# A change to a kernel

A Trainium2 kernel in raw Bass. Each change is traced through the code before it is run; then its result is given, and at the end why.

## The inputs

From the reference program:

~~~python
D_MODEL = 1024
BATCH = 1
SEQ = 512
DEPTH = 2
DEC_BATCH = 8
DEC_SEQ = 8
PAST_LEN = 4096
PAGE_SIZE = 128
N_META = 16
RET_HEADS = 4
RET_DK = 256
RET_DV = 512
RET_QK = RET_HEADS * RET_DK
RET_V = RET_HEADS * RET_DV
CHUNK = 128
ROPE_BASE = 10000.0
LRU_WIDTH = 1536
LRU_BLOCKS = 16
LRU_BLOCK = LRU_WIDTH // LRU_BLOCKS
CONV_W = 4
LRU_C = 8.0
EPS = 1e-6
SPLIT_IDX = (RET_QK,
             2 * RET_QK,
             2 * RET_QK + RET_V,
             2 * RET_QK + 2 * RET_V,
             2 * RET_QK + 2 * RET_V + LRU_WIDTH,
             2 * RET_QK + 2 * RET_V + 2 * LRU_WIDTH,
             2 * RET_QK + 2 * RET_V + 2 * LRU_WIDTH + D_MODEL)
IN_COLS = 2 * RET_QK + 2 * RET_V + 2 * LRU_WIDTH + 2 * D_MODEL
kernel_name = "hybrid_retention_rglru_meta_step"
_drawn_inputs = setup_inputs
def setup_inputs(seed: int = 0) -> dict:
    key = jax.random.key(seed)
    ks = jax.random.split(key, 24)
    f32 = jnp.float32
    a0 = jax.random.uniform(ks[12], (DEPTH, LRU_WIDTH), f32, 0.9, 0.999)
    return {
        "x_prompt": jax.random.normal(ks[0], (BATCH, SEQ, D_MODEL), f32),
        "x_sample": jax.random.normal(ks[1], (DEC_BATCH, DEC_SEQ, D_MODEL), f32),
        "state_ret": 0.3 * jax.random.normal(ks[2], (DEPTH, DEC_BATCH, RET_HEADS, RET_DK, RET_DV), f32),
        "state_conv": jax.random.normal(ks[3], (DEPTH, DEC_BATCH, CONV_W - 1, LRU_WIDTH), f32),
        "state_rglru": 0.5 * jax.random.normal(ks[4], (DEPTH, DEC_BATCH, LRU_WIDTH), f32),
        "meta_tokens": jax.random.normal(ks[5], (N_META, D_MODEL), f32),
        "ln_gain": 1.0 + 0.02 * jax.random.normal(ks[6], (DEPTH, D_MODEL), f32),
        "w_in": jax.random.normal(ks[7], (DEPTH, D_MODEL, IN_COLS), f32) * D_MODEL ** -0.5,
        "conv_w": jax.random.normal(ks[8], (DEPTH, CONV_W, LRU_WIDTH), f32) * CONV_W ** -0.5,
        "conv_b": 0.01 * jax.random.normal(ks[9], (DEPTH, LRU_WIDTH), f32),
        "w_r": jax.random.normal(ks[10], (DEPTH, LRU_BLOCKS, LRU_BLOCK, LRU_BLOCK), f32) * LRU_BLOCK ** -0.5,
        "b_r": 0.01 * jax.random.normal(ks[11], (DEPTH, LRU_WIDTH), f32),
        "w_i": jax.random.normal(ks[13], (DEPTH, LRU_BLOCKS, LRU_BLOCK, LRU_BLOCK), f32) * LRU_BLOCK ** -0.5,
        "b_i": 0.01 * jax.random.normal(ks[14], (DEPTH, LRU_WIDTH), f32),
        "lru_lambda": jnp.log(a0) - jnp.log1p(-a0),
        "gn_gain": 1.0 + 0.02 * jax.random.normal(ks[15], (DEPTH, RET_V), f32),
        "w_a": jax.random.normal(ks[16], (DEPTH, RET_V, D_MODEL), f32) * RET_V ** -0.5,
        "w_b": jax.random.normal(ks[17], (DEPTH, LRU_WIDTH, D_MODEL), f32) * LRU_WIDTH ** -0.5,
        "w_o": jax.random.normal(ks[18], (DEPTH, D_MODEL, D_MODEL), f32) * D_MODEL ** -0.5,
        "final_gain": 1.0 + 0.02 * jax.random.normal(ks[19], (D_MODEL,), f32),
    }
def setup_inputs(seed=0):
    import zlib
    import numpy as np
    out = dict(_drawn_inputs(seed))
    spreads = {}
    factors = {'b_r': 23.056, 'b_i': 8.0, 'gn_gain': 6.314, 'final_gain': 8.029}
    for name, (base, spread) in spreads.items():
        noise = np.random.default_rng([zlib.crc32(name.encode()), seed]).standard_normal(out[name].shape)
        drawn = base * np.exp(spread * noise) if base else spread * noise
        out[name] = __import__('jax').numpy.asarray(drawn.astype(out[name].dtype))
    for name, factor in factors.items():
        out[name] = (out[name] * factor).astype(out[name].dtype)
    return out
~~~

## The kernel

This version passes the check below. Parts that the changes do not touch are left out, as marked.

~~~python
import concourse.bass as bass
from concourse import mybir
from contextlib import ExitStack
import numpy as np
D_MODEL, DEPTH, SEQ, N_META = 1024, 2, 512, 16
DEC_BATCH, DEC_SEQ, PAST_LEN = 8, 8, 4096
HEADS, DK, DV = 4, 256, 512
LRU, LRU_BLOCK, CONV_W, LRU_C = 1536, 96, 4, 8.0
EPS, ROPE_BASE = 1e-6, 10000.0
P = 128
TP = N_META + SEQ
TS = DEC_BATCH * DEC_SEQ
T = TP + TS
HALF = T // 2
# ... lines 15 to 18 left out
TB = 5
TAIL = T - 4 * P
TAILP = TP - 4 * P
# ... lines 22 to 35 stand in the diff
C_D4 = 2 * T
C_KD = C_D4 + HEADS * TAIL
C_GQ = C_KD + HEADS * TB
C_GK = C_GQ + HEADS * DEC_SEQ
C_G8 = C_GK + HEADS * DEC_SEQ
C_ID = C_G8 + HEADS
C_ONE = C_ID + P
C_EPS = C_ONE + P
C_W = C_EPS + 1
# ... lines 45 to 85 left out
class Phase:
    def __init__(self, before, passes, units, jobs):
# ... lines 88 to 99 left out
        assert done == units and len(jobs) % RING == 0 and units % RING == 0
        self.after = (self.job0 + passes * len(jobs), self.unit0 + passes * units, self.full0 + passes * full)
# ... lines 102 to 120 stand in the diff
    l = []
# ... lines 122 to 132 left out
    at = (0, 0, 0)
# ... lines 134 to 136 left out
        at = out[name].after
# ... lines 138 to 140 left out
def trunk(nc, x_in, w_units, gate_w, packs, final_gain, consts, decay, state_ret,
# ... lines 142 to 144 left out
    MUL, ADD, SUB = ALU.mult, ALU.add, ALU.subtract
    ds = bass.ds
    ctx = ExitStack()
    with ctx:
# ... lines 149 to 161 left out
        cst = keep("cst", [P, C_W])
        dec = keep("dec", [P, TP])
        lp = keep("lp", [P, L_W])
        fgain = keep("fgain", [P, KT])
        gn_half = keep("gn_half", [P, HEADS * 4])
# ... lines 167 to 175 left out
        region = (top[0] + 31) // 32 * 32
        def place(plan, start):
            at, out = start, {}
            for name, shape, dt in plan:
                at = (at + 31) // 32 * 32
# ... lines 181 to 184 left out
        R = place([("qk", [P, 4, T], f32), ("qk_hi", [P, 4, T], f32r), ("vo", [P, TB * 512], f32),
                   ("vtok_lo", [P, TB, DV], f32r), ("vtok_hi", [P, TB, DV], f32r),
# ... lines 187 to 193 stand in the diff
        qk_lo = alias("qk_lo", R["qk"][0], [P, 4, T], f32r)
        ktok_lo = alias("ktok_lo", R["ktok"][0], [P, TB, DK], f32r)
        sc_lo = alias("sc_lo", R["sc"][0], [P, SC_W], f32r)
        oa = alias("oa", R["qk"][0], [P, 4, T])
# ... lines 198 to 201 left out
        ks_src = alias("ks_src", R["sc"][0], [P, 16, ROWS], f32r)
        vs_src = alias("vs_src", R["sc_hi"][0], [P, 4, DEC_BATCH, ROWS], f32r)
        v_t = vo[:, 0:4 * T].rearrange("p (c t) -> p c t", c=4)
        o_tok = vo[:, :].rearrange("p (j e) -> p j e", j=TB)
# ... lines 206 to 223 left out
        cos, sin = cst[:, C_COS:C_COS + T], cst[:, C_SIN:C_SIN + T]
        ident, ones = cst[:, C_ID:C_ID + P], cst[:, C_ONE:C_ONE + P]
        x_scr = nc.dram_tensor("x_scr", [DEPTH + 1, P, KT * T], f32, kind="Internal").ap()
# ... lines 227 to 232 stand in the diff
        unit_hi, unit_lo, unit_done = sem("unit_hi"), sem("unit_lo"), sem("unit_done")
        psum_full = sem("psum_full")
        bank_free = [sem(f"bank_free{i}") for i in range(RING)]
        const_in, x_ready, x_stored, x_again = (sem(n) for n in (
            "const_in", "x_ready", "x_stored", "x_again"))
        x_init = [sem(f"x_init{i}") for i in range(KT // 2)]
        sq_ready, sqs_ready, sum_ready, std_ready, xnf_ready, xnh_ready, xn_ready = (sem(n) for n in (
            "sq_ready", "sqs_ready", "sum_ready", "std_ready", "xnf_ready", "xnh_ready", "xn_ready"))
        lam_ready, lamexp_ready, par_ready = sem("lam_ready"), sem("lamexp_ready"), sem("par_ready")
        oapl_ready = sem("oapl_ready")
        acc_clear, qz_clear = sem("acc_clear"), sem("qz_clear")
        lp_in, dec_in, qk_ready = sem("lp_in"), sem("dec_in"), sem("qk_ready")
        kg_ready, ksh_ready, ks_ready, qkh_ready, qkl_ready, kt_ready, kth_ready = (sem(n) for n in (
            "kg_ready", "ksh_ready", "ks_ready", "qkh_ready", "qkl_ready", "kt_ready", "kth_ready"))
        vsh_ready, vs_ready, vth_ready, st_ready, scm_ready, sch_ready = (sem(n) for n in (
            "vsh_ready", "vs_ready", "vth_ready", "st_ready", "scm_ready", "sch_ready"))
        vt_ready, zt_ready, ktok_ready, vtok_ready, sc_ready = (sem(n) for n in (
            "vt_ready", "zt_ready", "ktok_ready", "vtok_ready", "sc_ready"))
        oraw_ready, o_last_full, var_ready, rsd_ready, on_ready = (sem(n) for n in (
            "oraw_ready", "o_last_full", "var_ready", "rsd_ready", "on_ready"))
# ... lines 253 to 258 stand in the diff
            "gwh_ready", "gwl_ready", "xch_ready", "xcl_ready"))
        gw_free, gw_in = sem("gw_free"), [sem("gw_in0"), sem("gw_in1")]
        xb_ready, xc_ready, zlt_ready, i_ready, at_ready, m_ready, sqrt_ready, ob_ready = (sem(n) for n in (
            "xb_ready", "xc_ready", "zlt_ready", "i_ready", "at_ready", "m_ready", "sqrt_ready", "ob_ready"))
        lru_left = sem("lru_left")
        lru_out, obh_ready, obl_ready = sem("lru_out"), sem("obh_ready"), sem("obl_ready")
        ga_ready, ga_used, gb_ready = sem("ga_ready"), sem("ga_used"), sem("gb_ready")
        mg_ready, mgh_ready, mgl_ready = sem("mg_ready"), sem("mgh_ready"), sem("mgl_ready")
        y_ready, y_stored, passed = sem("y_ready"), sem("y_stored"), sem("passed")
        def wait_job(eng, ph, l, it, name):
            p = PH[ph]
            if p.ends[name]:
                eng.wait_ge(unit_done, l * UNITS_LAYER + it * p.units + (p.unit0 + p.nth[name]))
            else:
                eng.wait_ge(psum_full, l * FULL_LAYER + it * p.full + (p.full0 + p.nth[name]))
        def apart(eng):
            eng.sem_inc(passed, 1)
        def psum_of(ph, name):
            return bank[PH[ph].index[name] % RING]
        def freed(ph, name):
            return bank_free[PH[ph].index[name] % RING]
        def wait_bank(eng, ph, l, it, name):
            p = PH[ph]
            n = p.index[name]
            eng.wait_ge(bank_free[n % RING], l * (JOBS_LAYER // RING) + it * (p.count // RING)
                        + ((p.job0 + n) // RING + 1))
# ... lines 285 to 323 left out
        def _(pool):
            pool.dma_start(lp[:, :], packs[0]).then_inc(lp_in, 16)
            pool.dma_start(dec[:, :], decay[0]).then_inc(dec_in, 16)
# ... lines 327 to 332 left out
            def power(tiles, rows, n):
                pool.wait_ge(var_ready, n)
                pool.tensor_tensor(rstd_gn[0:rows, tiles], mv[0:rows, tiles, 1], minus_half[0:rows, tiles],
                                   ALU.pow).then_inc(rsd_ready, 1)
            with pool.Fori(0, DEPTH) as l:
# ... lines 338 to 367 stand in the diff
                        apart(pool)
                        pool.tensor_tensor(oa_lo[what], oa[what], oa_hi[what].bitcast(f32), SUB).then_inc(oapl_ready, 1)
                    pool.dma_start(dec[:, :], decay[ds(h + 1, 1)].rearrange("o p w -> (o p) w")).then_inc(dec_in, 16)
                    pool.wait_ge(sp_ready, hh * 2 + 2)
# ... lines 372 to 377 stand in the diff
                    pool.sem_inc(ret_stored, 1)
# ... lines 379 to 421 left out
        def _(act):
# ... lines 423 to 437 left out
            with act.Fori(0, DEPTH) as l:
# ... lines 439 to 443 left out
                with act.Fori(0, HEADS) as h:
# ... lines 445 to 452 left out
                    for i in range(11):
# ... lines 454 to 460 left out
                        if 4 <= i < 8:
                            for n, (a, b) in enumerate(HALVES):
                                name = (("proj", i), n)
                                wait_job(act, "R", l, h, name)
                                act.activation(v_t[:, i - 4, a:b], psum_of("R", name)[:, 0:HALF], ACT.Copy)\
                                   .then_inc(freed("R", name), 1)
# ... lines 467 to 472 left out
                        if i == 2:
# ... lines 474 to 484 stand in the diff
                            act.activation(ktok_hi[0:TAILP, 4, :], ktok[0:TAILP, 4, :], ACT.Copy)
# ... lines 486 to 510 left out
                    for j in range(4):
                        name = ("inner", j)
                        wait_job(act, "R", l, h, name)
                        act.activation(o_tok[:, j, :], psum_of("R", name)[:, :], ACT.Copy)\
# ... lines 515 to 527 stand in the diff
                        act.wait_ge(oa_ready, hh * len(PIECES) + (k + 1))
                        what = (slice(None),) + piece
                        act.activation(oa_hi[what], oa[what], ACT.Copy).then_inc(oah_ready, 1)
# ... lines 531 to 533 left out
                act.wait_ge(ret_stored, l * HEADS + (HEADS + 1))
                act.sem_inc(gw_free, 2)
# ... lines 536 to 643 left out
        def _(dve):
# ... lines 645 to 648 left out
            for i in range(RING):
                dve.sem_inc(bank_free[i], 1)
# ... lines 651 to 656 stand in the diff
                    dve.tensor_tensor(part, sq[:, 0, :] if i == 1 else part, sq[:, i % 2, :], ADD)\
# ... lines 658 to 663 left out
            dve.sem_inc(x_ready, KT)
# ... lines 665 to 668 left out
            with dve.Fori(0, DEPTH) as l:
# ... lines 670 to 687 left out
                dve.wait_ge(x_stored, l * 16 + 16)
# ... lines 689 to 705 stand in the diff
                            name = (("proj", i), n)
                            dve.wait_ge(zt_ready, hh * 8 + ((i - 8) * 2 + n + 1))
                            wait_job(dve, "R", l, h, name)
                            dve.scalar_tensor_tensor(zz[:, i - 8, a:b], zz[:, i - 8, a:b], 1.0,
                                                     psum_of("R", name)[:, 0:HALF], ADD, MUL)\
                               .then_inc(freed("R", name), 1)
                    dve.drain()
                    for i in range(11):
                        if i < 4:
                            at = i // 2 * 2
                            for n, (a, b) in enumerate(HALVES):
                                name = (("proj", i), n)
                                wait_job(dve, "R", l, h, name)
                                ps = psum_of("R", name)[:, 0:HALF]
                                if i % 2 == 0:
                                    dve.tensor_tensor(qk[:, at, a:b], ps, cos[:, a:b], MUL)
                                    dve.tensor_tensor(qk[:, at + 1, a:b], ps, sin[:, a:b], MUL)\
                                       .then_inc(freed("R", name), 1)
                                else:
                                    dve.tensor_tensor(rot[:, 0, a:b], ps, sin[:, a:b], MUL)
                                    dve.tensor_tensor(rot[:, 1, a:b], ps, cos[:, a:b], MUL)\
                                       .then_inc(freed("R", name), 1)
                            dve.drain()
                            if i % 2:
                                dve.tensor_tensor(qk[:, at, :], qk[:, at, :], rot[:, 0, :], SUB)
                                dve.tensor_tensor(qk[:, at + 1, :], qk[:, at + 1, :], rot[:, 1, :], ADD)
                                dve.drain()
# ... lines 733 to 743 stand in the diff
                                dve.wait_ge(ret_stored, hh + 1)
                                dve.memset(ks_src[:, :, 24:32].bitcast(f32), 0.0)
# ... lines 746 to 753 left out
                        elif i >= 8:
# ... lines 755 to 765 stand in the diff
                        if i == 2:
# ... lines 767 to 788 left out
                        if i == 8:
                            for j in range(TB):
                                name, rows = ("vT", j), BLK[j]
                                dve.wait_ge(vth_ready, hh * TB + (j + 1))
                                dve.tensor_tensor(vtok_lo[0:rows, j, :], psum_of("R", name)[0:rows, :],
                                                  vtok_hi[0:rows, j, :].bitcast(f32), SUB)\
                                   .then_inc(freed("R", name), 1)
# ... lines 796 to 814 stand in the diff
                            dve.tensor_tensor(sc_lo[0:TAIL, SC_OFF[4]:SC_W], sc[0:TAIL, SC_OFF[4]:SC_W],
                                              sc_hi[0:TAIL, SC_OFF[4]:SC_W].bitcast(f32), SUB)
# ... lines 817 to 825 stand in the diff
                        dve.bn_aggr(mv[0:rows, j, :], stats[0:rows, j, :])
                        dve.drain()
                        last_op = dve.tensor_scalar(mv[0:rows, j, 1:2], mv[0:rows, j, 1:2], EPS, None, ADD)
# ... lines 829 to 835 stand in the diff
                        what = (slice(None),) + PIECES[k]
                        dve.wait_ge(oah_ready, hh * len(PIECES) + (k + 1))
                        dve.tensor_tensor(oa_lo[what], oa[what], oa_hi[what].bitcast(f32), SUB).then_inc(oal_ready, 1)
# ... lines 839 to 856 stand in the diff
                        gate(c, 0, 4 * P, psum_of("R", ("oT", c))[:, :]).then_inc(freed("R", ("oT", c)), 1)
# ... lines 858 to 861 left out
                    ps, last = psum_of("R", ("oT", 3)), psum_of("R", ("oT", 4))
                    gain = gn_half[:, ds(h * 4 + 3, 1)]
# ... lines 864 to 867 left out
# ... lines 868 to 876 stand in the diff
# ... lines 877 to 884 left out
                    for m in range(KT):
                        for n, (a, b) in enumerate(HALVES):
                            name = (("wa", m), n)
                            wait_job(dve, "R", l, h, name)
                            dve.tensor_tensor(acc[:, m, a:b], psum_of("R", name)[:, 0:HALF], acc[:, m, a:b], ADD)\
# ... lines 890 to 895 stand in the diff
# ... lines 896 to 1064 left out
        def _(pe):
# ... lines 1066 to 1070 left out
            def done(ph, name, ins):
                ends = PH[ph].ends[name]
                ins.then_inc(unit_done if ends else psum_full, ends or 1)
# ... lines 1074 to 1110 left out
            def three_of(ps, left_hi, left_lo, right_hi, right_lo, first, last):
                pe.matmul(ps, left_hi, right_hi, start=first, stop=False)
                pe.matmul(ps, left_lo, right_hi, start=False, stop=False)
                return pe.matmul(ps, left_hi, right_lo, start=False, stop=last)
            pe.wait_ge(const_in, 32)
            with pe.Fori(0, DEPTH) as l:
                square_sums(l)
                with pe.Fori(0, HEADS) as h:
                    hh = l * HEADS + h
                    def transposes(job, blocks, rows_of, source):
                        for j in range(blocks):
                            name = (job, j)
                            rows = rows_of[j]
                            wait_bank(pe, "R", l, h, name)
                            parts = source(j)
# ... lines 1126 to 1158 stand in the diff
                            pe.wait_ge(vs_ready, hh + 1)
                            transposes("vstack", 2, [P, P], lambda g: [
                                vs_src[:, c, 4 * g:4 * g + 4, :].rearrange("p b x -> p (b x)").bitcast(f32)
# ... lines 1162 to 1168 stand in the diff
                                wait_bank(pe, "R", l, h, name)
                                for c in range(2):
                                    keys, queries = slice(j * P, j * P + rows), slice(j * P + a, j * P + b)
                                    ins = three_of(psum_of("R", name)[0:rows, 0:b - a],
# ... lines 1173 to 1185 stand in the diff
                            at = slice(SC_OFF[j] + (i - j) * P, SC_OFF[j] + (i - j) * P + P)
                            ins = three_of(psum_of("R", name)[:, :], sc_hi[:, at], sc_lo[:, at],
# ... lines 1188 to 1190 left out
                    def prompt_state(c):
# ... lines 1192 to 1194 left out
                        for j in range(TB):
                            rows = slice(0, P if j < 4 else TAILP)
# ... lines 1197 to 1215 stand in the diff
                        wait_bank(pe, "R", l, h, name)
                        for j in range(4):
                            ins = pe.transpose(psum_of("R", name)[:, j * P:j * P + P],
# ... lines 1219 to 1221 left out
                    pe.wait_ge(on_ready, hh * 2 + 2)
# ... lines 1223 to 1230 stand in the diff
                        i = 12 + m // 2
                        if m % 2 == 0:
                            wait_unit("R", l, h, i)
                        for n, (a, b) in enumerate(HALVES):
                            name = (("wa", m), n)
                            wait_bank(pe, "R", l, h, name)
                            for c in range(4):
# ... lines 1238 to 1240 left out
                                    pe.wait_ge(oal_ready, hh * 3 + (1 if n == 0 else 2 if c == 0 else 3))
# ... lines 1242 to 1247 stand in the diff
                        for t in range(6):
                            project("L", l, it, ("proj", g, t), g * 6 + t)
                        pe.wait_ge(gwl_ready, gg + 1)
                        for t in range(3):
                            for gate in range(2):
                                for n, (a, b) in enumerate(HALVES):
# ... lines 1254 to 1256 left out
                                    for q, k in mine:
# ... lines 1258 to 1260 left out
                                        ins = three_of(psum_of("L", name)[:, 0:HALF], gw_hi[:, gate, cols],
# ... lines 1262 to 1317 left out
    for gate, w in enumerate((w_r, w_i)):
# ... lines 1319 to 1338 left out
    for at, name in ((L_CB, "conv_b"), (L_BR, "b_r"), (L_BI, "b_i"), (L_LAM, "lru_lambda")):
# ... lines 1340 to 1342 left out
    ins = {
        "x": x.T.reshape(KT, P, T).transpose(1, 0, 2).reshape(P, KT * T),
        "w_units": weight_stream(a["w_in"], a["w_a"], a["w_b"], a["w_o"]),
        "gate_w": gate_blocks(a["w_r"], a["w_i"]),
        "packs": packs,
        "final_gain": tiles(a["final_gain"]),
# ... lines 1349 to 1373 left out
~~~

## The check

Each version is built for the chip and then run in the instruction-level simulator with its race detector on. The run must end, and the outputs must be finite and agree with the reference within bounds. A version can fail by a data race, a semaphore race, a deadlock, NaN or inf, wrong values, a read of memory that it has not written, or a refusal by the build. The simulator fills memory that was never written with NaN and refuses most reads of bytes that still belong to an earlier tile.

## Change 1, to the kernel above

~~~diff
--- before.py
+++ after.py
@@ -22,14 +22,16 @@
 BLK = [P, P, P, P, TAIL]
 RING = 4
 AHEAD = 3
-S_RING = 3
+S_RING = 4
 PAIRS = ((0, 0), (0, 1), (1, 0), (1, 1), (1, 2), (2, 1), (2, 2))
-SCORE_JOBS = ((0, 0, 264), (0, 264, 528), (1, 0, 400), (2, 0, 136), (2, 136, 272),
-              (3, 0, 144), (4, 0, TAIL))
+SCORE_JOBS = ((0, 0, 264), (0, 264, 528), (1, 0, 400), (2, 0, 272), (3, 0, 144), (4, 0, TAIL))
+QUAD = 32
+PAIRED = 2
+ORDER = (0, 2, 4, 6, 1, 3, 5, 7)
 PIECES = ((0, slice(0, 4 * P)), (1, slice(0, 4 * P)), (2, slice(0, 4 * P)), (3, slice(0, HALF)),
           (slice(0, 3), slice(4 * P, T)), (3, slice(HALF, T)))
 SC_OFF = (0, 592, 1056, 1392, 1600)
-SC_W = 1600 + TAIL
+SC_W = 1600 + P
 ROWS = 32
 XPAD = TP + 3 + DEC_BATCH * (DEC_SEQ + 3)
 C_COS, C_SIN = 0, T
@@ -102,19 +104,16 @@
 def halves(name, ends):
     return [((name, 0), 0), ((name, 1), ends)]
 def phases():
-    def update(b):
-        return [(("update", b, c), 0) for c in range(2)]
     r = []
     for t in range(11):
         r += halves(("proj", t), 1)
         if t == 4:
-            r += [(("kT", j), 0) for j in range(TB)] + [(("kstack", g), 0) for g in range(2)]
+            r += [(("kT", n), 0) for n in range(3)] + [("kstack", 0)]
         if t == 8:
             r += [(("vT", j), 0) for j in range(TB)] + [(("vstack", g), 0) for g in range(2)]
         if t == 9:
-            r += update(0) + [(("score", n), 0) for n in range(len(SCORE_JOBS))] + update(1)
-    r += update(2) + [(("inner", j), 0) for j in range(3)] + update(3) + [(("inner", 3), 0)] + update(4)
-    r += [(("state", 0), 0)] + update(5) + update(6) + update(7) + [(("state", 1), 0)]
+            r += [(("score", n), 0) for n in range(len(SCORE_JOBS))]
+    r += [(("inner", j), 0) for j in range(4)] + [(("state", c), 0) for c in range(2)]
     r += [(("oT", c), 0) for c in range(4)] + [((("proj", 11), 0), 0), (("oT", 4), 0), ((("proj", 11), 1), 1)]
     for m in range(8):
         r += halves(("wa", m), m % 2)
@@ -187,7 +186,7 @@
                    ("ktok", [P, TB, DK], f32), ("ktok_hi", [P, TB, DK], f32r),
                    ("kst", [P, 2, DK], f32r), ("vst", [P, 2, DV], f32r), ("ks_tmp", [P, 16, DEC_SEQ], f32),
                    ("sc", [P, SC_W], f32), ("sc_hi", [P, SC_W], f32r),
-                   ("zz", [P, 4, T], f32), ("qz", [P, 2, 720], f32), ("S", [P, S_RING, 2, DV], f32)], region)
+                   ("zz", [P, 4, T], f32), ("qz", [P, 2, DEC_BATCH * QUAD], f32), ("S", [P, S_RING, 2, DV], f32)], region)
         qk, qk_hi, vo, vtok_lo, vtok_hi, ktok, ktok_hi, kst, vst, ks_tmp, sc, sc_hi, zz, qz, S = (
             R[n][1] for n in ("qk", "qk_hi", "vo", "vtok_lo", "vtok_hi", "ktok", "ktok_hi", "kst", "vst", "ks_tmp",
                               "sc", "sc_hi", "zz", "qz", "S"))
@@ -227,6 +226,7 @@
         bank = [ctx.enter_context(nc.psum_tensor(f"bank{i}", [P, 512], f32)) for i in range(RING)]
         o_last = ctx.enter_context(nc.psum_tensor("o_last", [P, 512], f32))
         sums = [ctx.enter_context(nc.psum_tensor(f"sums{i}", [P, 512], f32)) for i in range(2)]
+        grown = sums
         def sem(name):
             return ctx.enter_context(nc.semaphore(name))
         unit_in = [sem(f"unit_in{i}") for i in range(RING)]
@@ -253,6 +253,7 @@
         s_in = [sem(f"s_in{i}") for i in range(S_RING)]
         s_out = [sem(f"s_out{i}") for i in range(S_RING)]
         s_upd, sp_ready, sp_out = sem("s_upd"), sem("sp_ready"), sem("sp_out")
+        grown_full, grown_free = sem("grown_full"), sem("grown_free")
         oa_ready, oah_ready, oal_ready, r_done, ret_stored = (sem(n) for n in (
             "oa_ready", "oah_ready", "oal_ready", "r_done", "ret_stored"))
         gwh_ready, gwl_ready, xch_ready, xcl_ready = (sem(n) for n in (
@@ -338,30 +339,34 @@
                 pool.wait_ge(xn_ready, l * KT + KT)
                 pool.wait_ge(x_stored, l * 16 + 16)
                 apart(pool)
-                pool.memset(qz[:, :, :], 0.0).then_inc(qz_clear, 1)
+                pool.memset(qz[:, :, :], 0.0)
+                pool.memset(sc[:, SC_OFF[4]:SC_W], 0.0)
+                pool.drain().then_inc(qz_clear, 1)
                 with pool.Fori(0, HEADS) as h:
                     hh = l * HEADS + h
                     def uses(slot):
                         return len(range(slot, DEC_BATCH, S_RING))
-                    def load_state(b):
-                        s = b % S_RING
+                    def load_state(n):
+                        s, b = n % S_RING, ORDER[n]
                         src = state_ret[ds(l, 1), b, ds(h, 1), :].rearrange("l h (c p) e -> p (l h c) e", c=2)
                         pool.dma_start(S[:, s, :, :], src).then_inc(s_in[s], 16)
-                    for b in range(S_RING):
-                        load_state(b)
-                    for b in range(DEC_BATCH):
-                        s = b % S_RING
-                        pool.wait_ge(s_upd, hh * DEC_BATCH + (b + 1))
-                        apart(pool)
+                    def store_state(n):
+                        s, b = n % S_RING, ORDER[n]
                         dst = ret_s[ds(l, 1), b, ds(h, 1), :].rearrange("l h (c p) e -> p (l h c) e", c=2)
                         pool.dma_start(dst, S[:, s, :, :]).then_inc(s_out[s], 16)
-                        if b == 4:
-                            power(slice(0, 4), P, hh * 2 + 1)
-                        if b + S_RING < DEC_BATCH:
-                            pool.wait_ge(s_out[s], (hh * uses(s) + (b // S_RING + 1)) * 16)
+                    for n in range(S_RING):
+                        load_state(n)
+                    for pair in range(S_RING // PAIRED):
+                        pool.wait_ge(s_upd, hh * (DEC_BATCH // PAIRED) + (pair + 1))
+                        apart(pool)
+                        for n in range(pair * PAIRED, pair * PAIRED + PAIRED):
+                            store_state(n)
+                        for n in range(pair * PAIRED, pair * PAIRED + PAIRED):
+                            pool.wait_ge(s_out[n], (hh * uses(n) + 1) * 16)
                             apart(pool)
-                            load_state(b + S_RING)
-                    power(slice(4, 5), TAIL, hh * 2 + 2)
+                            load_state(n + S_RING)
+                    power(slice(0, 4), P, hh * 2 + 1)
+                    power(slice(4, 5), P, hh * 2 + 2)
                     for k in range(3):
                         what = (slice(None),) + PIECES[k]
                         pool.wait_ge(oah_ready, hh * len(PIECES) + (k + 1))
@@ -372,6 +377,11 @@
                     apart(pool)
                     dst = ret_p[ds(l, 1), ds(h, 1), :].rearrange("l h (c p) e -> p (l h c) e", c=2)
                     pool.dma_start(dst, Sp[:, :, :]).then_inc(sp_out, 16)
+                    for pair in range(S_RING // PAIRED, DEC_BATCH // PAIRED):
+                        pool.wait_ge(s_upd, hh * (DEC_BATCH // PAIRED) + (pair + 1))
+                        apart(pool)
+                        for n in range(pair * PAIRED, pair * PAIRED + PAIRED):
+                            store_state(n)
                     for s in range(S_RING):
                         pool.wait_ge(s_out[s], (hh * uses(s) + uses(s)) * 16)
                     pool.wait_ge(sp_out, hh * 16 + 16)
@@ -474,11 +484,9 @@
                             act.wait_ge(qk_ready, hh * 2 + 1)
                             act.activation(qk_hi[:, 0:2, :], qk[:, 0:2, :], ACT.Copy).then_inc(qkh_ready, 1)
                         if i == 4:
-                            for g in range(2):
-                                name = ("kstack", g)
-                                wait_job(act, "R", l, h, name)
-                                act.activation(kst[:, g, :], psum_of("R", name)[:, 0:DK], ACT.Copy)\
-                                   .then_inc(freed("R", name), 1)
+                            wait_job(act, "R", l, h, "kstack")
+                            act.activation(kst[:, :, :].rearrange("p g d -> p (g d)"), psum_of("R", "kstack")[:, :],
+                                           ACT.Copy).then_inc(freed("R", "kstack"), 1)
                             split_hi(act, "R", l, h, i)
                             act.wait_ge(kt_ready, hh + 1)
                             act.activation(ktok_hi[:, 0:4, :], ktok[:, 0:4, :], ACT.Copy)
@@ -515,13 +523,12 @@
                            .then_inc(freed("R", name), 1)
                         act.drain().then_inc(oraw_ready, 1)
                     for c in range(2):
-                        if c == 1:
-                            act.wait_ge(o_last_full, hh + 1)
-                            act.activation(o_tok[0:TAIL, 4, :], o_last[0:TAIL, :], ACT.Copy).then_inc(oraw_ready, 1)
                         name = ("state", c)
                         wait_job(act, "R", l, h, name)
                         act.activation(Sp[:, c, :], psum_of("R", name)[:, :], ACT.Copy).then_inc(freed("R", name), 1)
                         act.drain().then_inc(sp_ready, 1)
+                    act.wait_ge(o_last_full, hh + 1)
+                    act.activation(o_tok[:, 4, :], o_last[:, :], ACT.Copy).then_inc(oraw_ready, 1)
                     for k, piece in enumerate(PIECES):
                         if k in (3, 5):
                             tanh_z(11, (k // 5,))
@@ -651,6 +658,7 @@
             dve.sem_inc(ret_stored, 1)
             dve.sem_inc(lru_left, 1)
             dve.sem_inc(xc_ready, 1)
+            dve.sem_inc(grown_free, 1)
             def add_square(part, i, n):
                 if i:
                     dve.wait_ge(sq_ready, n)
@@ -689,17 +697,15 @@
                 apart(dve)
                 with dve.Fori(0, HEADS) as h:
                     hh = l * HEADS + h
-                    def update(b):
-                        s = b % S_RING
-                        uses = len(range(s, DEC_BATCH, S_RING))
-                        for c in range(2):
-                            name = ("update", b, c)
-                            dve.wait_ge(s_in[s], (hh * uses + (b // S_RING + 1)) * 16)
-                            wait_job(dve, "R", l, h, name)
+                    def grow(pair, c):
+                        dve.wait_ge(grown_full, hh * (2 * DEC_BATCH // PAIRED) + (pair * 2 + c + 1))
+                        for i in range(PAIRED):
+                            s = (pair * PAIRED + i) % S_RING
+                            dve.wait_ge(s_in[s], (hh * (DEC_BATCH // S_RING) + (pair * PAIRED // S_RING + 1)) * 16)
                             dve.scalar_tensor_tensor(S[:, s, c, :], S[:, s, c, :], cst[:, ds(h + C_G8, 1)],
-                                                     psum_of("R", name)[:, :], MUL, ADD)\
-                               .then_inc(freed("R", name), 1)
-                        dve.drain().then_inc(s_upd, 1)
+                                                     grown[i][:, :], MUL, ADD).then_inc(grown_free, 1)
+                        if c == 1:
+                            dve.drain().then_inc(s_upd, 1)
                     def silu(i, which=(0, 1)):
                         for n in which:
                             a, b = HALVES[n]
@@ -733,11 +739,14 @@
                             if i == 1:
                                 dve.wait_ge(qz_clear, l + 1)
                                 for c in range(2):
-                                    dve.tensor_tensor(
-                                        qz[:, c, TAILP:TAILP + 88 * 8].rearrange("p (b x) -> p b x", b=8)[:, :, 0:8],
-                                        qk[:, c, TP:T].rearrange("p (b x) -> p b x", b=8),
-                                        cst[:, ds(h * DEC_SEQ + C_GQ, DEC_SEQ)].rearrange("p (o x) -> p o x", o=1)
-                                        .to_broadcast([P, 8, 8]), MUL)
+                                    for g in range(2):
+                                        at = g * (QUAD + DEC_SEQ) + 16
+                                        dve.tensor_tensor(
+                                            qz[:, c, :].rearrange("p (j r) -> p j r", j=4)[:, :, at:at + DEC_SEQ],
+                                            qk[:, c, TP:T].rearrange("p (j r) -> p j r", j=4)
+                                            [:, :, g * DEC_SEQ:g * DEC_SEQ + DEC_SEQ],
+                                            cst[:, ds(h * DEC_SEQ + C_GQ, DEC_SEQ)].rearrange("p (o t) -> p o t", o=1)
+                                            .to_broadcast([P, 4, DEC_SEQ]), MUL)
                             if i % 2:
                                 dve.drain().then_inc(qk_ready, 1)
                             if i == 3:
@@ -755,11 +764,13 @@
                             silu(i)
                         if i == 4:
                             for j in range(TB):
-                                name, rows = ("kT", j), P if j < 4 else TAILP
+                                name, rows = ("kT", j // 2), P if j < 4 else TAILP
                                 wait_job(dve, "R", l, h, name)
-                                dve.tensor_scalar(ktok[0:rows, j, :], psum_of("R", name)[0:rows, 0:DK],
-                                                  cst[0:rows, ds(h * TB + (C_KD + j), 1)], None, MUL)\
-                                   .then_inc(freed("R", name), 1)
+                                at = j % 2 * DK
+                                made = dve.tensor_scalar(ktok[0:rows, j, :], psum_of("R", name)[0:rows, at:at + DK],
+                                                         cst[0:rows, ds(h * TB + (C_KD + j), 1)], None, MUL)
+                                if j % 2 or j == TB - 1:
+                                    made.then_inc(freed("R", name), 1)
                             dve.drain().then_inc(kt_ready, 1)
                         if i not in (8, 9):
                             split_lo(dve, "R", l, h, i)
@@ -796,19 +807,28 @@
                             dve.drain().then_inc(vtok_ready, 1)
                             split_lo(dve, "R", l, h, i)
                         if i == 9:
-                            update(0)
+                            grow(0, 0)
                             dve.wait_ge(dec_in, hh * 16 + 16)
-                            for n, (j, a, b) in enumerate(SCORE_JOBS):
+                            for n, (j, a, b) in enumerate(SCORE_JOBS[0:5]):
                                 name = ("score", n)
                                 wait_job(dve, "R", l, h, name)
-                                table = dec[:, a:b] if j < 4 else cst[0:TAIL, ds(h * TAIL + C_D4, TAIL)]
-                                dve.tensor_tensor(sc[0:BLK[j], SC_OFF[j] + a:SC_OFF[j] + b],
-                                                  psum_of("R", name)[0:BLK[j], 0:b - a], table, MUL)\
+                                dve.tensor_tensor(sc[:, SC_OFF[j] + a:SC_OFF[j] + b],
+                                                  psum_of("R", name)[:, 0:b - a], dec[:, a:b], MUL)\
                                    .then_inc(freed("R", name), 1)
+                            name = ("score", 5)
+                            wait_job(dve, "R", l, h, name)
+                            last, ps = sc[0:TAIL, SC_OFF[4]:SC_W], psum_of("R", name)
+                            dve.tensor_tensor(last[:, 0:TAILP], ps[0:TAIL, 0:TAILP],
+                                              cst[0:TAIL, ds(h * TAIL + C_D4, TAILP)], MUL)
+                            dve.tensor_tensor(
+                                last.rearrange("p (j r) -> p j r", j=4)[:, :, 16:32],
+                                ps[0:TAIL, TAILP:TAIL].rearrange("p (j r) -> p j r", j=4),
+                                cst[0:TAIL, ds(h * TAIL + (C_D4 + TAILP), TS)].rearrange("p (j r) -> p j r", j=4),
+                                MUL).then_inc(freed("R", name), 1)
                             for j in range(4):
                                 dve.memset(sc[:, SC_OFF[j + 1] - TS:SC_OFF[j + 1]], 0.0)
                             dve.drain().then_inc(scm_ready, 1)
-                            update(1)
+                            grow(0, 1)
                             dve.wait_ge(sch_ready, hh + 1)
                             dve.tensor_tensor(sc_lo[:, 0:SC_OFF[4]], sc[:, 0:SC_OFF[4]],
                                               sc_hi[:, 0:SC_OFF[4]].bitcast(f32), SUB)
@@ -817,9 +837,9 @@
                             dve.drain().then_inc(sc_ready, 1)
                             split_lo(dve, "R", l, h, i)
                         if i == 10:
-                            update(2)
+                            grow(1, 0)
                     def variance(j, last):
-                        rows = BLK[j]
+                        rows = P
                         dve.wait_ge(oraw_ready, hh * TB + (j + 1))
                         dve.bn_stats(stats[0:rows, j, :], o_tok[0:rows, j, :])
                         dve.drain()
@@ -829,7 +849,7 @@
                         if last:
                             last_op.then_inc(var_ready, 1)
                     def normalize(j):
-                        rows = BLK[j]
+                        rows = P
                         return dve.tensor_scalar(o_tok[0:rows, j, :], o_tok[0:rows, j, :], mv[0:rows, j, 0:1],
                                                  rstd_gn[0:rows, j:j + 1], SUB, MUL)
                     def low_oa(k):
@@ -839,18 +859,15 @@
                     def gate(c, a, b, ps):
                         return dve.scalar_tensor_tensor(oa[:, c, a:b], ps, gn_half[:, ds(h * 4 + c, 1)], zz[:, c, a:b],
                                                         MUL, MUL)
-                    for j in range(3):
+                    for j in range(2):
                         variance(j, False)
-                    update(3)
-                    update(4)
+                    grow(1, 1)
+                    variance(2, False)
                     variance(3, True)
                     dve.wait_ge(rsd_ready, hh * 2 + 1)
                     for j in range(4):
                         normalize(j)
                     dve.drain().then_inc(on_ready, 1)
-                    update(5)
-                    update(6)
-                    update(7)
                     variance(4, True)
                     for c in range(3):
                         wait_job(dve, "R", l, h, ("oT", c))
@@ -868,9 +885,16 @@
                     gate(3, 0, HALF, ps[:, 0:HALF]).then_inc(freed("R", ("oT", 3)), 1)
                     dve.drain().then_inc(oa_ready, 1)
                     wait_job(dve, "R", l, h, ("oT", 4))
+                    def samples(tile):
+                        return tile.rearrange("p (j r) -> p j r", j=4)
+                    def transposed(c):
+                        return last[:, c * P:c * P + P].rearrange("p (j r) -> p j r", j=4)[:, :, 16:32]
                     for c in range(3):
-                        gate(c, 4 * P, T, last[:, c * TAIL:c * TAIL + TAIL])
-                    dve.tensor_scalar(oa[:, 3, 4 * P:T], last[:, 3 * TAIL:4 * TAIL], gain, None, MUL)\
+                        gate(c, 4 * P, TP, last[:, c * P:c * P + TAILP])
+                        dve.scalar_tensor_tensor(samples(oa[:, c, TP:T]), transposed(c), gn_half[:, ds(h * 4 + c, 1)],
+                                                 samples(zz[:, c, TP:T]), MUL, MUL)
+                    dve.tensor_scalar(oa[:, 3, 4 * P:TP], last[:, 3 * P:3 * P + TAILP], gain, None, MUL)
+                    dve.tensor_scalar(samples(oa[:, 3, TP:T]), transposed(3), gain, None, MUL)\
                        .then_inc(freed("R", ("oT", 4)), 1)
                     dve.drain().then_inc(oa_ready, 1)
                     low_oa(3)
@@ -890,6 +914,8 @@
                                .then_inc(freed("R", name), 1)
                         if m % 2:
                             split_lo(dve, "R", l, h, 12 + m // 2)
+                        else:
+                            grow(2 + m // 4, m // 2 % 2)
                 dve.drain().then_inc(r_done, 1)
                 dve.wait_ge(ret_stored, l * HEADS + (HEADS + 1))
                 dve.wait_ge(lru_left, l + 1)
@@ -1126,33 +1152,46 @@
                             for c, part in enumerate(parts):
                                 ins = pe.transpose(psum_of("R", name)[0:rows, c * P:c * P + P], part, ident)
                             done("R", name, ins)
-                    def sequence(b):
-                        s = b % S_RING
-                        uses = len(range(s, DEC_BATCH, S_RING))
-                        pe.wait_ge(s_in[s], (hh * uses + (b // S_RING + 1)) * 16)
+                    def cross(pair):
                         for c in range(2):
-                            ins = pe.matmul(o_last[0:TAIL, :], qz[:, c, b * TAIL:(b + 1) * TAIL], S[:, s, c, :],
-                                            start=(b, c) == (0, 0), stop=(b, c) == (DEC_BATCH - 1, 1))
-                        if b == DEC_BATCH - 1:
+                            for n in range(pair * PAIRED, pair * PAIRED + PAIRED):
+                                s, b = n % S_RING, ORDER[n]
+                                at = b // 2 * QUAD
+                                if c == 0:
+                                    pe.wait_ge(s_in[s], (hh * (DEC_BATCH // S_RING) + (n // S_RING + 1)) * 16)
+                                ins = pe.matmul(o_last[at:at + QUAD, :], qz[:, c, b * QUAD:b * QUAD + QUAD],
+                                                S[:, s, c, :], start=(n < 4 and c == 0), stop=(n >= 4 and c == 1))
+                        if pair == DEC_BATCH // PAIRED - 1:
                             ins.then_inc(o_last_full, 1)
-                        rows = slice(b % 4 * ROWS, b % 4 * ROWS + 3 * DEC_SEQ)
-                        for c in range(2):
-                            name = ("update", b, c)
-                            wait_bank(pe, "R", l, h, name)
-                            done("R", name, pe.matmul(psum_of("R", name)[:, :], kst[rows, b // 4, c * P:c * P + P],
-                                                      vst[rows, b // 4, :], start=True, stop=True))
+                    def grow(pair, c):
+                        n = pair * 2 + c
+                        pe.wait_ge(grown_free, hh * (2 * DEC_BATCH) + (n * PAIRED + 1))
+                        for i in range(PAIRED):
+                            b = ORDER[pair * PAIRED + i]
+                            rows = slice(b % 4 * ROWS, b % 4 * ROWS + 3 * DEC_SEQ)
+                            ins = pe.matmul(grown[i][:, :], kst[rows, b // 4, c * P:c * P + P], vst[rows, b // 4, :],
+                                            start=True, stop=True)
+                        ins.then_inc(grown_full, 1)
                     project_first("R", l, h, xn_ready)
                     for i in range(2, 11):
                         project("R", l, h, ("proj", i), i)
                         if i == 4:
                             pe.wait_ge(qk_ready, hh * 2 + 2)
-                            rows = [P, P, P, P, TAILP]
-                            transposes("kT", TB, rows,
-                                       lambda j: [qk[:, 2 + c, j * P:j * P + rows[j]] for c in range(2)])
+                            transposes("kT", 3, [P, P, TAILP], lambda n: [
+                                qk[:, 2 + c, j * P:min(j * P + P, TP)]
+                                for j in range(2 * n, min(2 * n + 2, TB)) for c in range(2)])
                             pe.wait_ge(ks_ready, hh + 1)
-                            transposes("kstack", 2, [P, P], lambda g: [
-                                ks_src[:, c * 8 + 4 * g:c * 8 + 4 * g + 4, :].rearrange("p b x -> p (b x)").bitcast(f32)
-                                for c in range(2)])
+                            wait_bank(pe, "R", l, h, "kstack")
+                            for g in range(2):
+                                for c in range(2):
+                                    part = ks_src[:, c * 8 + 4 * g:c * 8 + 4 * g + 4, :].rearrange("p b x -> p (b x)")
+                                    at = (2 * g + c) * P
+                                    ins = pe.transpose(psum_of("R", "kstack")[:, at:at + P], part.bitcast(f32), ident)
+                            done("R", "kstack", ins)
+                        if i in (5, 6):
+                            if i == 5:
+                                pe.wait_ge(qk_ready, hh * 2 + 1)
+                            cross(i - 5)
                         if i == 8:
                             pe.wait_ge(vt_ready, hh + 1)
                             transposes("vT", TB, BLK, lambda j: [v_t[:, c, j * P:j * P + BLK[j]] for c in range(4)])
@@ -1162,7 +1201,7 @@
                                 for c in range(4)])
                         if i == 9:
                             pe.wait_ge(st_ready, hh + 1)
-                            sequence(0)
+                            grow(0, 0)
                             pe.wait_ge(qkl_ready, hh + 1)
                             for n, (j, a, b) in enumerate(SCORE_JOBS):
                                 name, rows = ("score", n), BLK[j]
@@ -1173,13 +1212,13 @@
                                                    qk_hi[:, 2 + c, keys], qk_lo[:, 2 + c, keys],
                                                    qk_hi[:, c, queries], qk_lo[:, c, queries], c == 0, c == 1)
                                 done("R", name, ins)
-                            sequence(1)
-                    sequence(2)
+                            grow(0, 1)
+                    grow(1, 0)
                     pe.wait_ge(vtok_ready, hh + 1)
                     pe.wait_ge(sc_ready, hh + 1)
                     for i in range(4):
-                        if i == 3:
-                            sequence(3)
+                        if i == 2:
+                            grow(1, 1)
                         name = ("inner", i)
                         wait_bank(pe, "R", l, h, name)
                         for j in range(i + 1):
@@ -1197,19 +1236,17 @@
                             ins = three_of(psum_of("R", name)[:, :], ktok_hi[rows, j, cols], ktok_lo[rows, j, cols],
                                            vtok_hi[rows, j, :], vtok_lo[rows, j, :], j == 0, j == TB - 1)
                         done("R", name, ins)
-                    sequence(4)
-                    at = slice(SC_OFF[4], SC_OFF[4] + TAIL)
-                    three_of(o_last[0:TAIL, :], sc_hi[0:TAIL, at], sc_lo[0:TAIL, at],
+                    at = slice(SC_OFF[4], SC_W)
+                    three_of(o_last[:, :], sc_hi[0:TAIL, at], sc_lo[0:TAIL, at],
                              vtok_hi[0:TAIL, 4, :], vtok_lo[0:TAIL, 4, :], False, False)
                     for j in range(4):
                         at = slice(SC_OFF[j] + (4 - j) * P, SC_OFF[j] + (4 - j) * P + TAIL)
                         three_of(o_last[0:TAIL, :], sc_hi[:, at], sc_lo[:, at],
                                  vtok_hi[:, j, :], vtok_lo[:, j, :], False, False)
                     prompt_state(0)
-                    sequence(5)
-                    sequence(6)
-                    sequence(7)
+                    cross(2)
                     prompt_state(1)
+                    cross(3)
                     pe.wait_ge(on_ready, hh * 2 + 1)
                     for c in range(4):
                         name = ("oT", c)
@@ -1223,8 +1260,7 @@
                     name = ("oT", 4)
                     wait_bank(pe, "R", l, h, name)
                     for c in range(4):
-                        ins = pe.transpose(psum_of("R", name)[:, c * TAIL:c * TAIL + TAIL],
-                                           o_tok[0:TAIL, 4, c * P:c * P + P], ident[0:TAIL, 0:TAIL])
+                        ins = pe.transpose(psum_of("R", name)[:, c * P:c * P + P], o_tok[:, 4, c * P:c * P + P], ident)
                     done("R", name, ins)
                     project("R", l, h, ("proj", 11), 11, (1,))
                     for m in range(KT):
@@ -1242,6 +1278,10 @@
                                 ins = three(psum_of("R", name)[:, 0:HALF], i % RING, m % 2 * 4 + c,
                                             oa_hi[:, c, a:b], oa_lo[:, c, a:b], c == 0, c == 3)
                             done("R", name, ins)
+                        if m % 2 == 0:
+                            grow(2 + m // 4, m // 2 % 2)
+                pe.wait_ge(grown_free, (l + 1) * (HEADS * 2 * DEC_BATCH) + 1)
+                apart(pe)
                 with pe.Fori(0, 2) as it:
                     for g in range(2):
                         gg = l * GROUPS + it * 2 + g
~~~

### Trace

1. Hunks in order.
- Constants: `S_RING` 4, six score jobs, `QUAD`, `PAIRED`, `ORDER`, `SC_W` = 1728.
- Phase R job list: kT 5→3, one kstack, updates gone, states adjacent.
- `qz` becomes [P,2,256]; `S` has four slots; `grown = sums`; new `grown_full`, `grown_free`.
- Pool: clears the `sc` tail with `qz`, and has a new load/store order in pairs.
- ACT: one kstack copy; `o_last` is copied whole after both states.
- DVE: `grow`, spread `qz`, packed kT reads, spread last score block, 128-row statistics, spread last gates.
- PE: `cross` and `grow` replace `sequence`; packed transposes; new layer-end wait.

2. Sizes. T = 592, TP = 528, TAIL = 80, TAILP = 16. Per partition, `S` grows by 4096 bytes, `qz` shrinks from 5760 to 2048 and `sc` plus `sc_hi` grow by 384, a net +768 bytes. The region total cannot be formed from the printed lines.

3. Job list. 22 (proj 0 to 10) + 4 + 7 + 6 + 4 + 2 + 7 + 16 = 68, and 68 % 4 = 0, so the assertion on `len(jobs) % RING` holds. PE issues kT 0-2, kstack, vT, vstack, scores, inner 0-3, state 0, 1, oT, wa in list order. Does each job free its bank once? kT frees at j = 1, 3, 4, which are jobs 0, 1, 2. Kstack frees once, on ACT. Score 5 frees on its second op. The counts match.

4. Packed transposes. kT job 0 puts (j=0,c=0), (0,1), (1,0), (1,1) at columns 0, 128, 256, 384; DVE reads `at = j % 2 * DK`. Job 2 has j = 4 only, `qk[:, 2+c, 512:528]`, 16 rows, and DVE reads 16 rows. Kstack writes (2g+c)*128, and `kst` flattened is g*256 + c*128. Both agree.

5. `qz` layout. j spans 64 columns. g=0 writes at 16, so batch 2j has its queries in columns 16:24 of its 32. g=1 writes at 56, which is 24:32 of batch 2j+1. Source rows j*16 + g*8 match batch 2j+g. The zeros elsewhere come from Pool's memset, followed by `pool.drain().then_inc(qz_clear, 1)`, and DVE waits for `l + 1` before writing. The operand shapes are all [P,4,8].

6. `o_last` accumulation. Could a start wipe another group? n = 0,1,2,3 have b = 0,2,4,6 and `at` = 0, 32, 64, 96, each starting at c = 0. Start clears bank × written quadrant only (the Trainium skill, "PSUM — Partial Sum Buffer"), so the four starts touch four quadrants. n = 4..7 (b = 1,3,5,7) return to them without start. `three_of(o_last[:, :], ...)` comes after cross(0) and cross(1), so every bit is set. The inner tail jobs use rows 0:80: rows 0:16 are the prompt and rows 16:80 receive zeros, because DVE memsets the last 64 columns of each `sc` block (528:592 for j=0, 1536:1600 for j=3). The stop flags fall on n >= 4, c = 1, the last writes of each quadrant.

7. Spread scores. Prompt columns are 0:16 of 1600:1728, samples are 16:32 of each 32. The product for samples has shape [80,4,16] on all three operands. Gap columns: does anything leave them nonzero or unwritten? Pool clears 1600:1728 each layer before `qz_clear`; DVE reaches the block only after that wait. `ks_src` aliases 512 columns of `sc`, below 1600. `vs_src` covers 1024 of `sc_hi`. `sc_lo` in place writes 0 − 0 = 0, so later heads still find zero. The ACT copy into `sc_hi` and the aliases at lines 198-201 are left out; nothing printed reaches the gap.

8. `o_last` reuse. cross(0) of the next head now starts at i = 5, before the old `st_ready` wait. Is ACT's copy done? PE waited `on_ready >= hh*2+2` in the previous head; variance 4 lies before that and waits oraw 5, the ACT copy's increment. Ordered. `qz` is covered by the `qk_ready` waits.

9. `S` slots. First trip: loads 0-3, cross(0), cross(1) read slots 0-3, then grow(0,0) on PE, whose increment DVE waits for before updating in place. Matmuls start and complete in program order ("TensorE: Matmul & The Clock Gate"), so the old state was read. After c = 1, drain raises `s_upd` to hh*4+1; Pool stores 0 and 1, waits `s_out` (hh*2+1)*16, then loads n = 4, 5. DVE pair 2 and PE n = 4 both wait (hh*2+2)*16. Last trip: pairs 2 and 3 wait `s_upd` hh*4+3 and +4, then `s_out` (hh*2+2)*16 before `ret_stored`. No two DMAs in flight share a semaphore.

10. `grown` handshake. DVE primes `grown_free` to 1 and adds 2 per grow. PE for n waits hh*16 + 2n + 1: 1, 3, ..., 15, and head 1 starts at 17, each after the first meaning both banks were read. `grown_full` adds one per grow; DVE waits hh*8 + n + 1. At layer end PE waits (l+1)*64 + 1 before `sums` can serve squares again. In the other direction the first grow follows `project_first` on `xn_ready`, past the norm's reads. In a pair the two matmuls go to separate banks, though rows start at 0 and 64.

11. Deadlock? PE: grow(0,0), scores, grow(0,1), grow(1,0), inner 0-1, grow(1,1), inner 2-3. DVE: grow(0,0), scores, grow(0,1), grow(1,0) at i = 10, variance 0-1, grow(1,1), variance 2-3. These agree. Pool finishes pairs 0 and 1 (`s_upd` +2 comes from grow(1,1)), having issued loads 4-7, before both powers; cross(2) and cross(3) need those loads only. The oapl pieces precede pair 2, and PE needs them before grow(2,0) after m = 0. ACT takes both states and then `o_last`; PE issues cross(3) after state 1. No cycle appears.

12. Late readers of `kst` and `vst`. grow(3,1) follows m = 6; the next overwrite by ACT waits for the kstack job, issued later on PE. DVE grows at m = 0, 2, 4, 6 as (2,0), (2,1), (3,0), (3,1), the same as PE.

13. 128-row statistics. Rows 32:48 and the other gaps of `o_last` are written as zeros, so the variance is EPS and the power is finite. Transposed columns 16:32 of each 32 are the samples, and `samples(oa)` gives [P,4,16] in batch order. DVE reads them after the oT 4 job.

14. Weighing. All counts and layouts close. The riskiest new access is the gap columns of `sc`, cleared once per layer; `pool.drain().then_inc(qz_clear, 1)` with DVE's wait closes it in the printed lines. The hidden aliases and the region total leave some doubt. The forecast is a pass.

Verdict before the run: it passes the check (chance of passing: 79 in 100).

### Result

The version read memory that it had not written, or went out of bounds.

~~~text
RuntimeError: Attempt to read data for sbuf tensor sc_80 (id: 37) accessed memory that's potentially conflicting with
  - sc_lo_87 (line 154, 
~~~

## Trying a fix

The cut message refuses a read through `sc` of bytes that conflict with `sc_lo`; its reading instruction is not shown. Pool zeroes columns 1600:1728 of `sc` once per layer. Each head then writes `sc_lo[0:TAIL, SC_OFF[4]:SC_W]` over the same bytes, gaps included. In the next head DVE rewrites columns 0:16 and the 16:32 part of each 32. Offsets 32:48, 64:80 and 96:112 keep `sc_lo` as their writer. The next full-tail read through `sc`, likely ACT's left-out copy into `sc_hi`, meets them. Step 7 argued only that their value stays zero. The narrowed score writes with the once-per-layer clear set this off. A repair can write the gaps through `sc` in every head. DVE before `scm_ready` is the place, since it orders them like the score writes; Pool's clear then serves nothing.

~~~diff
--- before.py
+++ after.py
@@ -341,5 +341,4 @@
                 apart(pool)
                 pool.memset(qz[:, :, :], 0.0)
-                pool.memset(sc[:, SC_OFF[4]:SC_W], 0.0)
                 pool.drain().then_inc(qz_clear, 1)
                 with pool.Fori(0, HEADS) as h:
@@ -828,4 +827,5 @@
                             for j in range(4):
                                 dve.memset(sc[:, SC_OFF[j + 1] - TS:SC_OFF[j + 1]], 0.0)
+                            dve.memset(last.rearrange("p (j r) -> p j r", j=4)[:, 1:4, 0:16], 0.0)
                             dve.drain().then_inc(scm_ready, 1)
                             grow(0, 1)
~~~

Rows 0:80 now get 16 prompt, 64 sample and 48 gap columns through `sc` in each head, all 128, before the drain that raises `scm_ready`. The three writes are disjoint, and they follow score 5, which PE issues after the previous head's reads. No semaphore count or space total changes. Rows 80:128 lose their clear, but printed readers stop at `TAIL`. Later heads and the second layer may still hide another fault, so a pass is likely but not sure. Chance of passing: 80 in 100.

The patched version passed the check.

The run confirms that a per-head write of the gaps through `sc` meets the check; the patched version was not run on a chip. It quiets the check by a real write, yet the program computes as before, since the gaps already held zero, provided that ACT's left-out copy fills `sc_hi` from the cleared `sc`. The new memset and the removed Pool clear were not tested separately. The reader named, ACT's left-out copy, stays a guess, but the printed DVE subtraction into `sc_lo` reads the same bytes through `sc`. The score writes were not narrowed: they cover 80 columns as before, and the block grew from 80 to 128.

## Why change 1 failed

The rule that decides is the stated check: most reads of bytes that still belong to an earlier tile are refused. Equal values do not change whose the bytes are.

Before the change the last block had 80 columns, and its product rewrote every one under `sc` in each head, so the in-place split never left a byte behind.

If `sc_hi` holds the copied zeros there, the gap holds 0 − 0 = 0, so a chip would read the intended zeros and only the checker objects (not run).

The trace in hindsight. Step 7 went wrong. It wrote "`sc_lo` in place writes 0 − 0 = 0, so later heads still find zero" and "nothing printed reaches the gap". The first statement is right about the value and contradicts the second, because the `sc_lo` write is itself what reaches the gap. The step tested what the bytes hold and not whose they are.

The printed code was enough: the alias line for `sc_lo`, a subtraction spanning `SC_OFF[4]:SC_W`, a clear outside `pool.Fori(0, HEADS)`, and products covering 16 + 4 × 16 = 80 of 128 columns. Running head 1 by hand leaves 48 columns last written as `sc_lo`.

Step 14 named these very columns as the riskiest access, then closed them with `pool.drain().then_inc(qz_clear, 1)`. That orders the once-per-layer clear before head 0's writes, and does nothing for head 1. The patched version instead writes the gaps in each head. The layout in step 5 and the handshake in step 10 hold. Step 10's remark that rows start at 0 and 64 fits pairs 0 and 1 only: by `ORDER`, pairs 2 and 3 start at 32 and 96, which had no part in the failure.

To carry over. When a change clears padding once outside a loop, run the second trip and check that every padded byte read was last written under the name that reads it; an in-place split into an alias takes the bytes over even when it stores the same zeros.
